# A change to a kernel

A Trainium2 kernel in raw Bass for eight cores. Each change is traced through the code before it is run; then its result is given, and at the end why.

## The inputs

From the reference program:

~~~python
D_MODEL = 1024
BATCH = 8
SEQ = 2048
DEPTH = 1
GDN_HEADS = 8
GDN_HEAD_DIM = 128
GDN_WIDTH = GDN_HEADS * GDN_HEAD_DIM
GDN_CONV = 4
CHUNK = 64
CONV_WIDTH = 1024
SHORT_CONV = 3
MIX_WIDTH = GDN_WIDTH + CONV_WIDTH
EPS = 1e-6
PROJ_SPLITS = (
    3 * GDN_WIDTH,
    GDN_WIDTH,
    GDN_HEADS,
    GDN_HEADS,
    CONV_WIDTH,
    CONV_WIDTH,
    CONV_WIDTH,
    CONV_WIDTH,
)
PROJ_WIDTH = sum(PROJ_SPLITS)
def setup_inputs(seed: int = 0) -> dict:
    key = jax.random.key(seed)
    ks = jax.random.split(key, 12)
    f32 = jnp.float32
    x = jax.random.normal(ks[0], (BATCH, SEQ, D_MODEL), f32)
    norm_in_w = 1.0 + 0.02 * jax.random.normal(ks[1], (DEPTH, D_MODEL), f32)
    w_in = jax.random.normal(ks[2], (DEPTH, D_MODEL, PROJ_WIDTH), f32) * D_MODEL ** -0.5
    conv_qkv_w = jax.random.normal(ks[3], (DEPTH, GDN_CONV, 3 * GDN_WIDTH), f32) * GDN_CONV ** -0.5
    A_log = jnp.log(jax.random.uniform(ks[4], (DEPTH, GDN_HEADS), f32, minval=1.0, maxval=16.0))
    dt = jnp.exp(jax.random.uniform(ks[5], (DEPTH, GDN_HEADS), f32,
                                    minval=math.log(1e-3), maxval=math.log(1e-1)))
    dt_bias = dt + jnp.log(-jnp.expm1(-dt))
    gdn_norm_w = 1.0 + 0.02 * jax.random.normal(ks[6], (DEPTH, GDN_HEAD_DIM), f32)
    conv_w = jax.random.normal(ks[7], (DEPTH, SHORT_CONV, CONV_WIDTH), f32) * SHORT_CONV ** -0.5
    conv_b = 0.01 * jax.random.normal(ks[8], (DEPTH, CONV_WIDTH), f32)
    w_out = jax.random.normal(ks[9], (DEPTH, MIX_WIDTH, D_MODEL), f32) * MIX_WIDTH ** -0.5
    final_norm_w = 1.0 + 0.02 * jax.random.normal(ks[10], (D_MODEL,), f32)
    return {"x": x, "norm_in_w": norm_in_w, "w_in": w_in, "conv_qkv_w": conv_qkv_w,
            "A_log": A_log, "dt_bias": dt_bias, "gdn_norm_w": gdn_norm_w,
            "conv_w": conv_w, "conv_b": conv_b, "w_out": w_out,
            "final_norm_w": final_norm_w}
~~~

## The kernel

This version passes the check below. Parts that the changes do not touch are left out, as marked.

~~~python
import numpy as np
from contextlib import ExitStack
import concourse.bass as bass
import concourse.mybir as mybir
from concourse.bass_utils import run_bass_kernel_spmd
F32 = mybir.dt.float32
BF16 = mybir.dt.bfloat16
F32R = mybir.dt.float32r
AF = mybir.ActivationFunctionType
ALU = mybir.AluOpType
L = 2048
D = 1024
NT = 16
EPS = 1e-6
NEG = -30000.0
NH = 8
NU = NH * 4
NXT = 6
T = 20.0
PROJ = {"k": 0.0, "q": 3.2, "v": 10.8}
CONV = {"k": 6.4, "q": 8.6, "v": 17.6}
Z_AT = 14.0
TURN_K, GRAM, QQ_AT, TURN_V = 11.0, 12.0, 17.2, 26.5
WINDOW = 25.0
SOLVE, BACK, SPREAD = 21.5, 33.0, 41.0
INV = {"Q": 44.6, "QT": 45.2, "Q2": 47.6, "QU": 48.2, "Q2T": 50.2, "Q2W": 52.4, "Q4T": 53.0, "Q4W": 55.8}
SCAN, TILE = 56.0, 5.0
OUT_AT, TURN_O = 87.4, 90.0
T_CONV = NU * T + 100.0
T_OUT = T_CONV + 128 * 2.0 + 10.0
def play(*streams):
    live = []
    for s in streams:
        at = next(s, None)
        if at is not None:
            live.append([at, len(live), s])
    while live:
        first = min(live, key=lambda e: (e[0], e[1]))
        at = next(first[2], None)
        if at is None:
            live.remove(first)
        else:
            first[0] = at
def bank_table():
    uses = []
    for n in range(NU):
        o = T * n
        for s in "kqv":
            uses.append((o + PROJ[s], o + PROJ[s] + 4.1, ("P" + s, n)))
            uses.append((o + CONV[s], o + CONV[s] + 3.2, ("C" + s, n)))
        uses.append((o + Z_AT, o + Z_AT + 4.5, ("Z", n)))
        uses.append((o + TURN_K, o + TURN_K + 1.5, ("KT", n)))
        uses.append((o + GRAM, o + GRAM + 3.4, ("G0", n)))
# ... lines 54 to 75 left out
BANKS = bank_table()
def chain_use(k, j, i):
    u = 12 * k + 3 * j + i
    return 5 + u % 2, u // 2
class Count:
    def __init__(self, sem):
        self.sem = sem
        self.n = 0
    def up(self, instruction):
        self.n += 1
        instruction.then_inc(self.sem, 1)
        return self.n
    def wait(self, engine):
        engine.wait_ge(self.sem, self.n)
def build_nc():
    nc = bass.Bass("TRN2", target_bir_lowering=False)
    def din(name, shape):
        return nc.dram_tensor(name, list(shape), F32, kind="ExternalInput").ap()
# ... lines 94 to 111 left out
    y_d = nc.dram_tensor("y", [L, D], F32, kind="ExternalOutput").ap()
    scr_g = nc.dram_tensor("scr_g", [NU, 512], F32, kind="Internal").ap()
    scr_x = nc.dram_tensor("scr_x", [2, 128, 512], F32, kind="Internal").ap()
    scr_uv = nc.dram_tensor("scr_uv", [2, 32, 512], F32, kind="Internal").ap()
# ... lines 116 to 118 left out
    def sb(name, shape, dt=F32):
        return es.enter_context(nc.sbuf_tensor("s_" + name, list(shape), dt))
    def sbe(name, shape, dt=F32):
        return esE.enter_context(nc.sbuf_tensor("s_" + name, list(shape), dt))
    def sbg(name, shape, dt=F32):
        return esG.enter_context(nc.sbuf_tensor("s_" + name, list(shape), dt))
    def sem(name):
        return es.enter_context(nc.semaphore(name))
# ... lines 127 to 130 left out
    identb = sb("identb", [128, 128], BF16)
    ltri = sb("ltri", [128, 128])
    ones = sb("ones", [128, 128])
    mneg = sb("mneg", [128, 128])
    offm = sb("offm", [128, 128])
    diagm = sb("diagm", [128, 128])
    id16 = sb("id16", [32, 16, 16])
    gnw = sb("gnw", [128, 1])
    cqw = sb("cqw", [128, 96])
# ... lines 140 to 147 left out
    PB = [es.enter_context(nc.psum_tensor(f"p_pb{i}", [128, 512], F32)) for i in range(8)]
# ... lines 149 to 158 left out
    kq = sbg("kq", [128, 4, 2, 512], F32R)
    Vs = sbg("Vs", [128, 3, 4, 128], F32R)
    AQ = sbg("AQ", [128, 4, 4, 128], F32R)
    Xoff = sbg("Xoff", [128, 2, 4, 128], F32R)
    Q1, Q1T, Q2, Q2T, Q4T = (sbg(n, [128, 4, 128], F32R) for n in ("Q1", "Q1T", "Q2", "Q2T", "Q4T"))
    xp = {s: sbg("xp" + s, [128, 515], F32R) for s in "kqv"}
    dg = {s: sbg("dg" + s, [128, 4, 128], F32R) for s in "kqv"}
    vT = sbg("vT", [128, 512], F32R)
    zs = sbg("zs", [128, NT, 128], BF16)
    gc = sbg("gc", [128, 8, NT])
# ... lines 169 to 174 left out
    Grow = [sbg(f"Grow{i}", [128, 512]) for i in range(2)]
    td = sbg("td", [128, 512])
# ... lines 177 to 188 left out
    junk2 = sbg("junk2", [128, 4, 128])
    junk4 = sbg("junk4", [128, 4, 128])
    Xf = sbg("Xf", [128, 4, 128], F32R)
    Xb = sbg("Xb", [32, 16, 16])
    Uw = sbg("Uw", [32, 16, 16])
    tw = sbg("tw", [32, 16, 16])
    UVb = sbg("UVb", [32, 16, 2, 16])
    UVc = sbg("UVc", [128, 4, 2, 16])
    UV = sbg("UV", [128, 2, 4, 128], F32R)
    W = [sbg(f"W{i}", [128, 4, 128], F32R) for i in range(2)]
    Ks = [sbg(f"Ks{i}", [128, 4, 128], F32R) for i in range(4)]
    zt = [sbg(f"zt{i}", [128, 128], F32R) for i in range(2)]
    yv = [sbg(f"yv{i}", [128, 128], F32R) for i in range(2)]
    Sst = [sbg(f"S{i}", [128, 128], F32R) for i in range(2)]
    Ob = [sbg(f"Ob{i}", [128, 4, 128]) for i in range(2)]
    ob = [sbg(f"ob{i}", [128, 4, 128], BF16) for i in range(2)]
    esG.close()
    mixC = sb("mixC", [128, 8, L], BF16)
    Csb = [sb(f"Csb{i}", [128, 512]) for i in range(2)]
# ... lines 208 to 218 left out
    id_in, nw_in, c_sp, c_pool = sem("id_in"), sem("nw_in"), sem("c_sp"), sem("c_pool")
# ... lines 220 to 222 left out
    fn_in = sem("fn_in")
    xr_in = [sem(f"xr_in{i}") for i in range(3)]
    y_out = [sem(f"y_out{i}") for i in range(3)]
    g_out, x_out, xb_in, uv_out, uv_in = (sem(n) for n in ("g_out", "x_out", "xb_in", "uv_out", "uv_in"))
    gr_in = [sem(f"gr_in{i}") for i in range(2)]
    idb_ok, idr_ok, ones_ok, ea_ok = (sem(n) for n in ("idb_ok", "idr_ok", "ones_ok", "ea_ok"))
    sq1_ok, ms1_ok, rs1_ok, hb_ok, hp_full, hTa_ok, hTd_ok = (
        sem(n) for n in ("sq1_ok", "ms1_ok", "rs1_ok", "hb_ok", "hp_full", "hTa_ok", "hTd_ok"))
    bg_mm, bg_ok, beta_ok, dt_ok, sp_ok, g3_ok, gc_mm, gc_ok, gt_mm, gt_ok, ec_all, nec_ok, dl_ok, ed_all = (
        sem(n) for n in ("bg_mm", "bg_ok", "beta_ok", "dt_ok", "sp_ok", "g3_ok", "gc_mm", "gc_ok", "gt_mm", "gt_ok",
                         "ec_all", "nec_ok", "dl_ok", "ed_all"))
    full = [sem(f"b{i}_full") for i in range(8)]
    read = [sem(f"b{i}_read") for i in range(8)]
    tail_ok, dg_ok = sem("tail_ok"), sem("dg_ok")
    td_ok, dm_ok, ec_ok, qc_ok, nk_ok, pk_ok, sk_ok, xoff_ok, uvb_ok, uv_ok, s0_ok, osq_ok, mo_ok, ro_ok, ob_ok = (
        sem(n) for n in ("td_ok", "dm_ok", "ec_ok", "qc_ok", "nk_ok", "pk_ok", "sk_ok", "xoff_ok", "uvb_ok", "uv_ok", "s0_ok",
                         "osq_ok", "mo_ok", "ro_ok", "ob_ok"))
    xp30_ok, acc3_ok, mixc_ok, sq3_ok, ms3_ok, rs3_ok, y_ok = (
        sem(n) for n in ("xp30_ok", "acc3_ok", "mixc_ok", "sq3_ok", "ms3_ok", "rs3_ok", "y_ok"))
    own_act, own_dve, own_pool = sem("own_act"), sem("own_dve"), sem("own_pool")
    N_SP = 16 * 11
    N_POOL = 16
    def blk(tb):
        return slice(tb * 512, (tb + 1) * 512)
    def tok(t):
        return slice(t * 128, (t + 1) * 128)
    def bank(key):
        return PB[BANKS[key][0]]
    def wait_full(h, key):
        b, i = BANKS[key]
        h.wait_ge(full[b], i + 1)
    def wait_read(h, key):
        b, i = BANKS[key]
        h.wait_ge(read[b], i + 1)
    def wait_free(h, key):
        b, i = BANKS[key]
        if i:
            h.wait_ge(read[b], i)
    def filled(key, instruction):
        instruction.then_inc(full[BANKS[key][0]], 1)
    def taken(key, instruction):
        instruction.then_inc(read[BANKS[key][0]], 1)
    def wait_chain_full(h, k, j, i):
        b, c = chain_use(k, j, i)
        h.wait_ge(full[b], c + 1)
    def wait_chain_read(h, k, j, i):
        b, c = chain_use(k, j, i)
        h.wait_ge(read[b], c + 1)
    def wait_chain_free(h, k, j, i):
        b, c = chain_use(k, j, i)
        if c:
            h.wait_ge(read[b], c)
    def wait_state(h, k, j):
        if k % 4 == 0 and j == 0:
            h.wait_ge(s0_ok, k // 4 + 1)
        elif j:
            wait_chain_read(h, k, j - 1, 2)
        else:
            wait_chain_read(h, k - 1, 3, 2)
    with nc.Block() as block:
        @block.sync
        def _(sp):
# ... lines 285 to 300 left out
            def decay_rows(n):
                if n >= 2:
                    yield T * (n - 2) + WINDOW + 1.0
                    sp.wait_ge(ec_ok, n - 1)
                else:
                    yield T * (n - 3)
                sp.dma_start(out=Grow[n % 2][:], in_=scr_g[n:n + 1, :].partition_broadcast(128)).then_inc(gr_in[n % 2], 16)
            def blocks(n):
                s = n % 2
                yield T * n + 16.8
                wait_read(sp, ("G0", n))
                wait_read(sp, ("G1", n))
                sp.dma_start(out=scr_x[s], in_=Xf[:].rearrange("p t n -> p (t n)").bitcast(F32)).then_inc(x_out, 16)
                yield T * n + 18.8
                sp.wait_ge(x_out, 16 * (n + 1))
                for t in range(4):
                    diag = bass.AP(scr_x.tensor, s * 65536 + t * 128, [[16 * 512 + 16, 8], [512, 16], [1, 16]])
                    sp.dma_start(out=Xb[t * 8:(t + 1) * 8], in_=diag).then_inc(xb_in, 16)
                yield T * n + BACK + 0.1
                sp.wait_ge(uvb_ok, n + 1)
                sp.dma_start(out=scr_uv[s], in_=UVb[:].rearrange("p a u b -> p (a u b)")).then_inc(uv_out, 16)
                yield T * n + BACK + 2.2
                sp.wait_ge(uv_out, 16 * (n + 1))
                if n:
                    sp.wait_ge(uv_ok, 2 * n)
                rows = bass.AP(scr_uv.tensor, s * 16384, [[32, 128], [4096, 4], [1, 32]])
                sp.dma_start(out=UVc[:].rearrange("p t u b -> p t (u b)"), in_=rows).then_inc(uv_in, 16)
            play(*[f(n) for n in range(NU) for f in (decay_rows, blocks)])
            wait_read(sp, ("TU", NU - 1))
            sp.dma_start(out=fnwb[:], in_=fnw_d.partition_broadcast(128)).then_inc(fn_in, 16)
            for t in range(2):
                sp.dma_start(out=xr[t][:], in_=x_d[tok(t), :]).then_inc(xr_in[t], 16)
            for t in range(NT):
                if t + 2 < NT:
# ... lines 335 to 343 left out
        def _(pool):
# ... lines 345 to 347 left out
            def load_w(n):
                if 2 <= n <= NH + 1:
                    wait_full(pool, ("Z", 4 * (n - 2) + 3))
                elif n > NH + 1:
                    wait_full(pool, ("c3", 4 * (n - 2 - NH) + 3))
                pool.dma_start(out=wbuf[n % 2][:], in_=wsg_d[n].rearrange("(c p) n -> p c n", p=128)).then_inc(
                    w_in[n % 2], 16)
            def taps(hd, s):
                g = "qkv".index(s) * 8 + hd
                for j in range(4):
                    i = pool.tensor_scalar(out=dg[s][:, j, :], in0=ident[:], scalar1=cqw[:, j * 24 + g:j * 24 + g + 1],
                                           scalar2=1.0, op0=ALU.mult, op1=ALU.mult)
                i.then_inc(dg_ok, 1)
            def heads(n):
                for s in "kqv":
                    yield T * n + CONV[s] + 2.4
                    wait_full(pool, ("C" + s, n))
                    if n % 4 == 3:
                        pool.memset(xp[s][:, 0:3].bitcast(F32), 0.0).then_inc(tail_ok, 1)
                        if n + 1 < NU:
                            taps(n // 4 + 1, s)
                    else:
                        pool.tensor_copy(out=xp[s][:, 0:3], in_=xp[s][:, 512:515].bitcast(F32)).then_inc(tail_ok, 1)
            def weights(n):
                yield T * n + 18.5
                if n % 4 == 3:
                    load_w(n // 4 + 2)
            def decay_matrix(n):
                hd, tg = divmod(n, 4)
                yield T * (n - 1) + 11.4
                pool.wait_ge(gr_in[n % 2], 16 * (n // 2 + 1))
                if n:
                    pool.wait_ge(dm_ok, n)
                else:
                    pool.wait_ge(gc_ok, 2)
                    pool.wait_ge(c_sp, N_SP)
                own.up(pool.tensor_tensor(out=td[:].rearrange("p (t n) -> p t n", t=4),
                                          in0=Grow[n % 2][:].rearrange("p (t n) -> p t n", t=4),
                                          in1=gc[:, hd, 4 * tg:4 * tg + 4].unsqueeze(2).to_broadcast([128, 4, 128]),
                                          op=ALU.subtract))
                yield T * (n - 1) + 11.5
                own.wait(pool)
                pool.tensor_tensor(out=td[:].rearrange("p (t n) -> p t n", t=4), in0=td[:].rearrange("p (t n) -> p t n", t=4),
                                   in1=mneg[:].unsqueeze(1).to_broadcast([128, 4, 128]), op=ALU.add).then_inc(td_ok, 1)
            def gram(n):
                if n % 4 == 0:
                    yield T * n + SCAN - 0.9
                    if n:
                        wait_chain_read(pool, n - 1, 3, 2)
                    pool.memset(Sst[0][:].bitcast(F32), 0.0).then_inc(s0_ok, 1)
            def parts(n):
# ... lines 399 to 401 left out
                if n >= 2:
                    wait_full(pool, ("QT", n - 2))
                pool.tensor_tensor(out=Xoff[:, n % 2, :, :], in0=Xf[:].bitcast(F32),
                                   in1=offm[:].unsqueeze(1).to_broadcast([128, 4, 128]), op=ALU.mult).then_inc(xoff_ok, 1)
                yield T * n + SOLVE
                if n:
                    pool.wait_ge(uv_out, 16 * n)
                own.up(pool.tensor_copy(out=Uw[:], in_=id16[:]))
                pool.wait_ge(xb_in, 64 * (n + 1))
                for i in range(15, 0, -1):
                    yield T * n + SOLVE + 0.75 * (16 - i)
                    own.wait(pool)
                    own.up(pool.tensor_tensor(out=tw[:, 0:i, i:16], in0=Xb[:, 0:i, i:i + 1].to_broadcast([32, i, 16 - i]),
                                              in1=Uw[:, i:i + 1, i:16].to_broadcast([32, i, 16 - i]), op=ALU.mult))
                    own.wait(pool)
                    own.up(pool.tensor_tensor(out=Uw[:, 0:i, i:16], in0=Uw[:, 0:i, i:16], in1=tw[:, 0:i, i:16],
                                              op=ALU.subtract))
                yield T * n + BACK
                own.wait(pool)
                pool.tensor_copy(out=UVb[:, :, 0, :], in_=Uw[:])
                pool.tensor_copy(out=UVb[:, :, 1, :], in_=Uw[:].rearrange("p a b -> p b a")).then_inc(uvb_ok, 1)
            def decayed(n):
                yield T * n + WINDOW + 2.5
                pool.wait_ge(ec_ok, n + 1)
                wait_read(pool, ("Cq", n))
                if n >= 3:
                    pool.wait_ge(full[7], n - 2)
                pool.tensor_tensor(out=qc[n % 3][:], in0=kq[:, n % 4, 1, :].bitcast(F32), in1=Ec[:],
                                   op=ALU.mult).then_inc(qc_ok, 1)
            load_w(0)
            load_w(1)
            pool.wait_ge(c_sp, N_SP)
            pool.wait_ge(id_in, 16)
            for s in "kqv":
                taps(0, s)
                pool.memset(xp[s][:, 0:3].bitcast(F32), 0.0).then_inc(tail_ok, 1)
            play(*[f(n) for n in range(NU) for f in (heads, weights, decay_matrix, gram, parts, decayed)])
            wait_read(pool, ("TU", NU - 1))
            for q4 in range(4):
                pool.dma_start(out=wo[:, q4 * 4:(q4 + 1) * 4, :],
# ... lines 442 to 462 left out
        def _(pe):
# ... lines 464 to 482 left out
            def decays():
                g3f = g3[:].rearrange("p h t -> p (h t)")
                yield 3.0
                pe.wait_ge(c_sp, N_SP)
                pe.wait_ge(ones_ok, 1)
                pe.wait_ge(g3_ok, 8)
                pe.matmul(PB[6][:, 0:128], lhsT=ltri[:], rhs=g3f, start=True, stop=True)
                pe.matmul(PB[6][:, 128:256], lhsT=ones[:], rhs=g3f, start=True, stop=True).then_inc(gc_mm, 1)
                yield 6.0
                pe.wait_ge(gc_ok, 2)
                pe.transpose(out=PB[7][:, 0:128], in_=gc[:].rearrange("p h t -> p (h t)"), identity=ident[:]).then_inc(gt_mm, 1)
            def project(n):
# ... lines 495 to 497 left out
                def projection(s):
                    key = ("P" + s, n)
                    for c in range(8):
                        yield T * n + PROJ[s] + 0.4 * c
                        if c == 0:
                            if s == "k" and tb == 0:
                                pe.wait_ge(w_in[hd % 2], 16 * (hd // 2 + 1))
                            wait_free(pe, key)
                        i = pe.matmul(bank(key)[:, :], lhsT=w[:, c, col[s]:col[s] + 128], rhs=hT[:, c, blk(tb)],
                                      start=(c == 0), stop=(c == 7))
                    filled(key, i)
                def conv(s):
                    key = ("C" + s, n)
                    for j in range(4):
                        yield T * n + CONV[s] + 0.55 * j
                        if j == 0:
                            pe.wait_ge(dg_ok, 3 * hd + "kqv".index(s) + 1)
                            pe.wait_ge(tail_ok, 3 * n + "kqv".index(s) + 1)
                            wait_read(pe, ("P" + s, n))
                            wait_free(pe, key)
                        i = pe.matmul(bank(key)[:, :], lhsT=dg[s][:, j, :], rhs=xp[s][:, j:j + 512], start=(j == 0), stop=(j == 3))
                    filled(key, i)
# ... lines 520 to 530 left out
                        i = pe.matmul(bank(key)[:, tok(tt)], lhsT=hT[:, c, tok(4 * tb + tt)], rhs=w[:, c, 384:512],
                                      start=(c == 0), stop=(c == 7))
                filled(key, i)
                yield from conv("v")
            def gram(n):
                r = n % 4
                yield T * n + TURN_K
                key = ("KT", n)
                wait_read(pe, ("Ck", n))
                wait_free(pe, key)
                for j in range(4):
                    i = pe.matmul(bank(key)[:, tok(j)], lhsT=kq[:, r, 0, tok(j)], rhs=identr[:], start=True, stop=True)
                filled(key, i)
                for half in range(2):
                    yield T * n + GRAM + 0.4 * half
                    key = ("G%d" % half, n)
                    if half == 0:
                        wait_read(pe, ("Cq", n))
                    wait_free(pe, key)
                    for jj in range(2):
                        j = tok(2 * half + jj)
                        i = pe.matmul(bank(key)[:, jj * 256:(jj + 1) * 256].rearrange("p (a n) -> p a n", a=2),
                                      lhsT=kq[:, r, 0, j], rhs=kq[:, r, :, j], start=True, stop=True)
                    filled(key, i)
                yield T * n + QQ_AT
                key = ("QQ", n)
                wait_free(pe, key)
                for j in range(4):
                    i = pe.matmul(bank(key)[:, tok(j)], lhsT=kq[:, r, 1, tok(j)], rhs=kq[:, r, 1, tok(j)], start=True, stop=True)
                filled(key, i)
                yield T * n + TURN_V
                key = ("VT", n)
                wait_read(pe, ("Cv", n))
                wait_free(pe, key)
                for j in range(4):
                    i = pe.matmul(bank(key)[:, tok(j)], lhsT=vT[:, tok(j)], rhs=identr[:], start=True, stop=True)
                filled(key, i)
            def invert(n):
                u, v, xo, w = UV[:, 0, :, :], UV[:, 1, :, :], Xoff[:, n % 2, :, :], W[n % 2]
                def four(name, left, right):
                    wait_free(pe, (name, n))
                    for j in range(4):
                        i = pe.matmul(bank((name, n))[:, tok(j)], lhsT=left[:, j, :], rhs=right[:, j, :], start=True, stop=True)
                    filled((name, n), i)
# ... lines 575 to 600 left out
            def scan(n):
                r = n % 4
                for j in range(4):
# ... lines 604 to 624 left out
                    if j == 0:
                        pe.wait_ge(qc_ok, n + 1)
                        if n:
                            pe.wait_ge(read[7], n)
                    pe.matmul(PB[7][:, tok(j)], lhsT=qc[n % 3][:, tok(j)], rhs=s[:], start=True, stop=False)
                    i = pe.matmul(PB[7][:, tok(j)], lhsT=AQ[:, r, j, :], rhs=yv[j % 2][:], start=False, stop=True)
                i.then_inc(full[7], 1)
            def turn(n):
                yield T * n + TURN_O
                key = ("TU", n)
                pv = bank(key)[:, 0:256].bitcast(BF16)
                pe.wait_ge(ob_ok, n + 1)
                wait_free(pe, key)
                for j in range(4):
                    i = pe.transpose(out=pv[:, tok(j)], in_=ob[n % 2][:, j, :], identity=identb[:])
                filled(key, i)
            play(decays(), *[f(n) for n in range(NU) for f in (project, gram, invert, scan, turn)])
            for c in range(8):
# ... lines 643 to 667 left out
        def _(act):
            own = Count(own_act)
            def squares(t):
                act.wait_ge(x_in[t % NXT], 16 * (t // NXT + 1))
                act.activation(out=junk[:], in_=xt[t % NXT][:], func=AF.Square, accum_out=st1[:, t, 0:1]).then_inc(sq1_ok, 1)
                act.wait_ge(ms1_ok, t + 1)
                own.up(act.activation(out=st1[:, t, 2:3], in_=st1[:, t, 1:2], func=AF.Ln))
                own.wait(act)
                act.activation(out=st1[:, t, 3:4], in_=st1[:, t, 2:3], func=AF.Exp, scale=-0.5).then_inc(rs1_ok, 1)
            def turned_in(t):
                pv = PB[t % 2][:, :].bitcast(BF16).rearrange("p (c n) -> p c n", c=8)
                act.wait_ge(hp_full, t + 1)
                act.copy(out=hT[:, 0:4, tok(t)], in_=pv[:, 0:4, :]).then_inc(hTa_ok, 1)
# ... lines 681 to 712 left out
            def project(n):
                r = n % 4
                def shifted(s):
                    wait_full(act, ("P" + s, n))
                    if n:
                        act.wait_ge(tail_ok, 3 * n + "kqv".index(s) + 1)
                    taken(("P" + s, n), act.copy(out=xp[s][:, 3:515], in_=bank(("P" + s, n))[:, :]))
# ... lines 720 to 737 left out
                if n >= 4:
                    act.wait_ge(ob_ok, n - 3)
                taken(("Z", n), act.activation(out=zs[:, 4 * r:4 * r + 4, :].rearrange("p a n -> p (a n)"),
                                               in_=bank(("Z", n))[:, :], func=AF.Silu))
                yield T * n + CONV["v"] + 2.3
                wait_full(act, ("Cv", n))
                if n:
                    wait_full(act, ("VT", n - 1))
                taken(("Cv", n), act.activation(out=vT[:], in_=bank(("Cv", n))[:, :], func=AF.Silu))
            def window(n):
                h = slice(4 * (n % 4), 4 * (n % 4) + 4)
                o = slice(4 * ((n - 3) % 4), 4 * ((n - 3) % 4) + 4)
                yield T * n + WINDOW if n >= 0 else 12.0
                if 0 <= n < NU:
                    act.wait_ge(nk_ok, 4 * (n + 1))
                    own.up(act.activation(out=sk[:, h], in_=nk[:, h], func=AF.Ln, bias=EPS))
                if n >= 3:
                    act.wait_ge(mo_ok, n - 2)
                    own.up(act.activation(out=ro[:, o], in_=mo[:, o], func=AF.Ln))
                if 0 <= n < NU:
                    own.wait(act)
                    act.activation(out=sk[:, h], in_=sk[:, h], func=AF.Exp, scale=0.5).then_inc(sk_ok, 1)
                if n >= 3:
                    own.wait(act)
                    act.activation(out=ro[:, o], in_=ro[:, o], func=AF.Exp, scale=-0.5).then_inc(ro_ok, 1)
                if n + 1 < NU:
                    act.wait_ge(td_ok, n + 2)
                    if n >= 1:
                        wait_read(act, ("G1", n - 1))
                    act.activation(out=Dm[(n + 1) % 2][:], in_=td[:], func=AF.Exp).then_inc(dm_ok, 1)
                if 0 <= n < NU:
                    act.wait_ge(gr_in[n % 2], 16 * (n // 2 + 1))
                    if n:
                        act.wait_ge(qc_ok, n)
                    act.activation(out=Ec[:], in_=Grow[n % 2][:], func=AF.Exp).then_inc(ec_ok, 1)
            def invert(n):
                for name, tile, at in (("Q", Q1, INV["Q"] + 0.8), ("QT", Q1T, INV["QT"] + 0.8), ("Q2", Q2, INV["Q2"] + 0.8),
                                       ("Q2T", Q2T, INV["Q2T"] + 0.7), ("Q4T", Q4T, INV["Q4T"] + 0.7)):
                    yield T * n + at
                    wait_full(act, (name, n))
                    taken((name, n), act.copy(out=tile[:].rearrange("p t n -> p (t n)"), in_=bank((name, n))[:, :]))
            def scan(n):
                r = n % 4
                for j in range(4):
# ... lines 782 to 784 left out
                    act.wait_ge(pk_ok, n + 1)
                    act.mul(out=yv[j % 2][:], in_=PB[b][:, 0:128], mul=pk[:, 4 * r + j:4 * r + j + 1]).then_inc(read[b], 1)
                yield T * n + SCAN + 20.0
                act.wait_ge(read[7], n + 1)
                for j in range(4):
                    act.activation(out=junk2[:, j, :], in_=Ob[n % 2][:, j, :], func=AF.Square,
                                   accum_out=so[:, 4 * r + j:4 * r + j + 1]).then_inc(osq_ok, 1)
            def turned(n):
                hd, tg = divmod(n, 4)
                yield T * n + TURN_O + 0.6
                wait_full(act, ("TU", n))
                taken(("TU", n), act.mul(out=mixT[:, hd, blk(tg)], in_=bank(("TU", n))[:, 0:256].bitcast(BF16), mul=gnw[:, 0:1]))
            play(*[window(n) for n in range(-1, NU + 3)], *[f(n) for n in range(NU) for f in (project, invert, scan, turned)])
# ... lines 798 to 819 left out
        def _(dve):
# ... lines 821 to 824 left out
            def squares(t):
                dve.wait_ge(sq1_ok, t + 1)
                dve.tensor_scalar(out=st1[:, t, 1:2], in0=st1[:, t, 0:1], scalar1=1.0 / D, scalar2=EPS, op0=ALU.mult,
                                  op1=ALU.add).then_inc(ms1_ok, 1)
            def turned_in(t):
                pv = PB[t % 2][:, :].bitcast(BF16).rearrange("p (c n) -> p c n", c=8)
                dve.wait_ge(hTa_ok, t + 1)
                dve.tensor_copy(out=hT[:, 4:8, tok(t)], in_=pv[:, 4:8, :]).then_inc(hTd_ok, 1)
# ... lines 833 to 923 left out
                dve.wait_ge(sk_ok, n + 1)
                taken(key, dve.tensor_tensor(out=Vs[:, n % 3, :, :], in0=bank(key)[:, :].rearrange("p (t n) -> p t n", t=4),
                                             in1=sk[:, h].unsqueeze(2).to_broadcast([128, 4, 128]), op=ALU.mult))
            def spread(n):
                for u in (1, 0):
                    yield T * n + SPREAD + 0.7 * (1 - u)
                    dve.wait_ge(uv_in, 16 * (n + 1))
                    if n:
                        wait_read(dve, ("QU", n - 1))
                    dve.tensor_tensor(out=UV[:, u, :, :].rearrange("p t (b n) -> p t b n", b=8),
                                      in0=UVc[:, :, u, :].unsqueeze(2).to_broadcast([128, 4, 8, 16]),
                                      in1=diagm[:].rearrange("p (b n) -> p b n", b=8).unsqueeze(1).to_broadcast([128, 4, 8, 16]),
                                      op=ALU.mult).then_inc(uv_ok, 1)
            def invert(n):
                w = W[n % 2][:].rearrange("p t n -> p (t n)")
                for name in ("QU", "Q2W", "Q4W"):
                    yield T * n + INV[name] + 0.7
                    wait_full(dve, (name, n))
                    if name == "QU":
                        taken((name, n), dve.tensor_tensor(out=w, in0=UV[:, 0, :, :].rearrange("p t n -> p (t n)").bitcast(F32),
                                                           in1=bank((name, n))[:, :], op=ALU.subtract))
                    else:
                        wait_read(dve, ("QU" if name == "Q2W" else "Q2W", n))
                        taken((name, n), dve.tensor_tensor(out=w, in0=w.bitcast(F32), in1=bank((name, n))[:, :], op=ALU.add))
            def scan(n):
                hd, r = divmod(n, 4)
                h = slice(4 * r, 4 * r + 4)
                for j in range(4):
# ... lines 952 to 958 left out
                    dve.scalar_tensor_tensor(out=zt[j % 2][:], in0=PB[b][:, 0:128], scalar=nec[:, hd, t:t + 1],
                                             in1=Vs[:, n % 3, j, :].bitcast(F32), op0=ALU.mult, op1=ALU.add).then_inc(read[b], 1)
                    yield at + 3.8
                    b, _ = chain_use(n, j, 2)
# ... lines 963 to 966 left out
                    dve.scalar_tensor_tensor(out=Sst[(t + 1) % 2][:], in0=Sst[t % 2][:].bitcast(F32), scalar=egl[:, hd, t:t + 1],
                                             in1=PB[b][:, 0:128], op0=ALU.mult, op1=ALU.add).then_inc(read[b], 1)
                yield T * n + SCAN + 19.2
                dve.wait_ge(full[7], n + 1)
                if n >= 2:
                    dve.wait_ge(ob_ok, n - 1)
                dve.tensor_copy(out=Ob[n % 2][:].rearrange("p t n -> p (t n)"), in_=PB[7][:, :]).then_inc(read[7], 1)
                yield T * n + SCAN + 22.5
                dve.wait_ge(osq_ok, 4 * (n + 1))
                own.wait(dve)
                dve.scalar_tensor_tensor(out=mo[:, h], in0=so[:, h], scalar=1.0 / 128, in1=eq[:, h], op0=ALU.mult,
                                         op1=ALU.add).then_inc(mo_ok, 1)
                yield T * n + OUT_AT
                dve.wait_ge(ro_ok, n + 1)
                wait_read(dve, ("Z", n))
                if n >= 2:
                    wait_full(dve, ("TU", n - 2))
                for j in range(4):
                    i = dve.scalar_tensor_tensor(out=ob[n % 2][:, j, :], in0=Ob[n % 2][:, j, :],
                                                 scalar=ro[:, 4 * r + j:4 * r + j + 1], in1=zs[:, 4 * r + j, :], op0=ALU.mult,
                                                 op1=ALU.mult)
                i.then_inc(ob_ok, 1)
            play(*[f(n) for n in range(NU) for f in (gram, spread, invert, scan)])
            for n in range(32):
                c, tb = divmod(n, 4)
                a = n % 2
# ... lines 993 to 1029 left out
_NC_CACHE = {}
def _host_layout(inputs):
# ... lines 1032 to 1034 left out
    for hd in range(8):
# ... lines 1036 to 1042 left out
    cqw = np.ascontiguousarray(np.asarray(inputs["conv_qkv_w"][0], dtype=f).reshape(4, 24, 128).transpose(2, 0, 1)).reshape(128, 96)
# ... lines 1044 to 1048 left out
    mneg = np.where(i[None, :] >= i[:, None], 0.0, NEG).astype(f)
    offm = (i[None, :] // 16 > i[:, None] // 16).astype(f)
    diagm = (i[None, :] // 16 == i[:, None] // 16).astype(f)
    id16 = np.tile(np.eye(16, dtype=f).reshape(1, 256), (32, 1))
    common = dict(
        wsg=wsg, wsm=wsm, wout=np.ascontiguousarray(inputs["w_out"][0], dtype=f),
        cqw=cqw, cw=cw, cb=cb,
# ... lines 1056 to 1063 left out
def kernel(**inputs):
    x = np.asarray(inputs["x"], dtype=np.float32)
    common = _host_layout(inputs)
    if "nc" not in _NC_CACHE:
        _NC_CACHE["nc"] = build_nc()
    nc = _NC_CACHE["nc"]
    in_maps = [dict(common, x=np.ascontiguousarray(x[b])) for b in range(8)]
    res = run_bass_kernel_spmd(nc, in_maps, core_ids=list(range(8)))
    return np.stack([np.asarray(r["y"], dtype=np.float32) for r in res.results], axis=0)
~~~

## The check

Each version is built for the chip and then run in the instruction-level simulator with its race detector on. The run must end, and the outputs must be finite and agree with the reference within bounds. A version can fail by a data race, a semaphore race, a deadlock, NaN or inf, wrong values, a read of memory that it has not written, or a refusal by the build. The simulator fills memory that was never written with NaN and refuses most reads of bytes that still belong to an earlier tile.

## Change 1, to the kernel above

~~~diff
--- before.py
+++ after.py
@@ -18,13 +18,13 @@
 NXT = 6
 T = 20.0
 PROJ = {"k": 0.0, "q": 3.2, "v": 10.8}
-CONV = {"k": 6.4, "q": 8.6, "v": 17.6}
+CONV = {"k": 6.4, "q": 8.6, "v": 16.0}
 Z_AT = 14.0
 TURN_K, GRAM, QQ_AT, TURN_V = 11.0, 12.0, 17.2, 26.5
 WINDOW = 25.0
-SOLVE, BACK, SPREAD = 21.5, 33.0, 41.0
-INV = {"Q": 44.6, "QT": 45.2, "Q2": 47.6, "QU": 48.2, "Q2T": 50.2, "Q2W": 52.4, "Q4T": 53.0, "Q4W": 55.8}
-SCAN, TILE = 56.0, 5.0
+SOLVE, BACK, SPREAD = 21.5, 37.5, 45.0
+INV = {"Q": 49.1, "QT": 49.7, "Q2": 52.1, "QU": 52.7, "Q2T": 54.7, "Q2W": 56.9, "Q4T": 57.5, "Q4W": 60.3}
+SCAN, TILE = 60.0, 5.0
 OUT_AT, TURN_O = 87.4, 90.0
 T_CONV = NU * T + 100.0
 T_OUT = T_CONV + 128 * 2.0 + 10.0
@@ -47,7 +47,8 @@
         o = T * n
         for s in "kqv":
             uses.append((o + PROJ[s], o + PROJ[s] + 4.1, ("P" + s, n)))
-            uses.append((o + CONV[s], o + CONV[s] + 3.2, ("C" + s, n)))
+            if s != "v":
+                uses.append((o + CONV[s], o + CONV[s] + 3.2, ("C" + s, n)))
         uses.append((o + Z_AT, o + Z_AT + 4.5, ("Z", n)))
         uses.append((o + TURN_K, o + TURN_K + 1.5, ("KT", n)))
         uses.append((o + GRAM, o + GRAM + 3.4, ("G0", n)))
@@ -161,8 +162,9 @@
     AQ = sbg("AQ", [128, 4, 4, 128], F32R)
     Xoff = sbg("Xoff", [128, 2, 4, 128], F32R)
     Q1, Q1T, Q2, Q2T, Q4T = (sbg(n, [128, 4, 128], F32R) for n in ("Q1", "Q1T", "Q2", "Q2T", "Q4T"))
-    xp = {s: sbg("xp" + s, [128, 515], F32R) for s in "kqv"}
-    dg = {s: sbg("dg" + s, [128, 4, 128], F32R) for s in "kqv"}
+    xp = {s: sbg("xp" + s, [128, 515], F32 if s == "v" else F32R) for s in "kqv"}
+    dg = {s: sbg("dg" + s, [128, 4, 128], F32R) for s in "kq"}
+    cv = sbg("cv", [128, 512])
     vT = sbg("vT", [128, 512], F32R)
     zs = sbg("zs", [128, NT, 128], BF16)
     gc = sbg("gc", [128, 8, NT])
@@ -189,10 +191,9 @@
     junk2 = sbg("junk2", [128, 4, 128])
     junk4 = sbg("junk4", [128, 4, 128])
     Xf = sbg("Xf", [128, 4, 128], F32R)
-    Xb = sbg("Xb", [32, 16, 16])
-    Uw = sbg("Uw", [32, 16, 16])
+    Xb = [sbg(f"Xb{i}", [32, 16, 16]) for i in range(2)]
     tw = sbg("tw", [32, 16, 16])
-    UVb = sbg("UVb", [32, 16, 2, 16])
+    UVb = [sbg(f"UVb{i}", [32, 16, 2, 16]) for i in range(2)]
     UVc = sbg("UVc", [128, 4, 2, 16])
     UV = sbg("UV", [128, 2, 4, 128], F32R)
     W = [sbg(f"W{i}", [128, 4, 128], F32R) for i in range(2)]
@@ -200,8 +201,8 @@
     zt = [sbg(f"zt{i}", [128, 128], F32R) for i in range(2)]
     yv = [sbg(f"yv{i}", [128, 128], F32R) for i in range(2)]
     Sst = [sbg(f"S{i}", [128, 128], F32R) for i in range(2)]
-    Ob = [sbg(f"Ob{i}", [128, 4, 128]) for i in range(2)]
-    ob = [sbg(f"ob{i}", [128, 4, 128], BF16) for i in range(2)]
+    Ob = sbg("Ob", [128, 4, 128])
+    ob = sbg("ob", [128, 4, 128], BF16)
     esG.close()
     mixC = sb("mixC", [128, 8, L], BF16)
     Csb = [sb(f"Csb{i}", [128, 512]) for i in range(2)]
@@ -223,7 +224,8 @@
     fn_in = sem("fn_in")
     xr_in = [sem(f"xr_in{i}") for i in range(3)]
     y_out = [sem(f"y_out{i}") for i in range(3)]
-    g_out, x_out, xb_in, uv_out, uv_in = (sem(n) for n in ("g_out", "x_out", "xb_in", "uv_out", "uv_in"))
+    g_out, x_out, uv_out, uv_in = (sem(n) for n in ("g_out", "x_out", "uv_out", "uv_in"))
+    xb_in = [sem(f"xb_in{i}") for i in range(2)]
     gr_in = [sem(f"gr_in{i}") for i in range(2)]
     idb_ok, idr_ok, ones_ok, ea_ok = (sem(n) for n in ("idb_ok", "idr_ok", "ones_ok", "ea_ok"))
     sq1_ok, ms1_ok, rs1_ok, hb_ok, hp_full, hTa_ok, hTd_ok = (
@@ -233,7 +235,7 @@
                          "ec_all", "nec_ok", "dl_ok", "ed_all"))
     full = [sem(f"b{i}_full") for i in range(8)]
     read = [sem(f"b{i}_read") for i in range(8)]
-    tail_ok, dg_ok = sem("tail_ok"), sem("dg_ok")
+    tail_ok, dg_ok, cv_ok, vt_ok = (sem(n) for n in ("tail_ok", "dg_ok", "cv_ok", "vt_ok"))
     td_ok, dm_ok, ec_ok, qc_ok, nk_ok, pk_ok, sk_ok, xoff_ok, uvb_ok, uv_ok, s0_ok, osq_ok, mo_ok, ro_ok, ob_ok = (
         sem(n) for n in ("td_ok", "dm_ok", "ec_ok", "qc_ok", "nk_ok", "pk_ok", "sk_ok", "xoff_ok", "uvb_ok", "uv_ok", "s0_ok",
                          "osq_ok", "mo_ok", "ro_ok", "ob_ok"))
@@ -312,14 +314,16 @@
                 wait_read(sp, ("G1", n))
                 sp.dma_start(out=scr_x[s], in_=Xf[:].rearrange("p t n -> p (t n)").bitcast(F32)).then_inc(x_out, 16)
                 yield T * n + 18.8
+                if n >= 2:
+                    sp.wait_ge(uvb_ok, n - 1)
                 sp.wait_ge(x_out, 16 * (n + 1))
                 for t in range(4):
                     diag = bass.AP(scr_x.tensor, s * 65536 + t * 128, [[16 * 512 + 16, 8], [512, 16], [1, 16]])
-                    sp.dma_start(out=Xb[t * 8:(t + 1) * 8], in_=diag).then_inc(xb_in, 16)
-                yield T * n + BACK + 0.1
+                    sp.dma_start(out=Xb[s][t * 8:(t + 1) * 8], in_=diag).then_inc(xb_in[s], 16)
+                yield T * n + BACK + 1.7
                 sp.wait_ge(uvb_ok, n + 1)
-                sp.dma_start(out=scr_uv[s], in_=UVb[:].rearrange("p a u b -> p (a u b)")).then_inc(uv_out, 16)
-                yield T * n + BACK + 2.2
+                sp.dma_start(out=scr_uv[s], in_=UVb[s][:].rearrange("p a u b -> p (a u b)")).then_inc(uv_out, 16)
+                yield T * n + BACK + 4.0
                 sp.wait_ge(uv_out, 16 * (n + 1))
                 if n:
                     sp.wait_ge(uv_ok, 2 * n)
@@ -360,11 +364,14 @@
                 i.then_inc(dg_ok, 1)
             def heads(n):
                 for s in "kqv":
-                    yield T * n + CONV[s] + 2.4
-                    wait_full(pool, ("C" + s, n))
+                    yield T * n + (20.0 if s == "v" else CONV[s] + 2.4)
+                    if s == "v":
+                        pool.wait_ge(cv_ok, 4 * (n + 1))
+                    else:
+                        wait_full(pool, ("C" + s, n))
                     if n % 4 == 3:
                         pool.memset(xp[s][:, 0:3].bitcast(F32), 0.0).then_inc(tail_ok, 1)
-                        if n + 1 < NU:
+                        if n + 1 < NU and s != "v":
                             taps(n // 4 + 1, s)
                     else:
                         pool.tensor_copy(out=xp[s][:, 0:3], in_=xp[s][:, 512:515].bitcast(F32)).then_inc(tail_ok, 1)
@@ -372,23 +379,6 @@
                 yield T * n + 18.5
                 if n % 4 == 3:
                     load_w(n // 4 + 2)
-            def decay_matrix(n):
-                hd, tg = divmod(n, 4)
-                yield T * (n - 1) + 11.4
-                pool.wait_ge(gr_in[n % 2], 16 * (n // 2 + 1))
-                if n:
-                    pool.wait_ge(dm_ok, n)
-                else:
-                    pool.wait_ge(gc_ok, 2)
-                    pool.wait_ge(c_sp, N_SP)
-                own.up(pool.tensor_tensor(out=td[:].rearrange("p (t n) -> p t n", t=4),
-                                          in0=Grow[n % 2][:].rearrange("p (t n) -> p t n", t=4),
-                                          in1=gc[:, hd, 4 * tg:4 * tg + 4].unsqueeze(2).to_broadcast([128, 4, 128]),
-                                          op=ALU.subtract))
-                yield T * (n - 1) + 11.5
-                own.wait(pool)
-                pool.tensor_tensor(out=td[:].rearrange("p (t n) -> p t n", t=4), in0=td[:].rearrange("p (t n) -> p t n", t=4),
-                                   in1=mneg[:].unsqueeze(1).to_broadcast([128, 4, 128]), op=ALU.add).then_inc(td_ok, 1)
             def gram(n):
                 if n % 4 == 0:
                     yield T * n + SCAN - 0.9
@@ -404,22 +394,22 @@
                 pool.tensor_tensor(out=Xoff[:, n % 2, :, :], in0=Xf[:].bitcast(F32),
                                    in1=offm[:].unsqueeze(1).to_broadcast([128, 4, 128]), op=ALU.mult).then_inc(xoff_ok, 1)
                 yield T * n + SOLVE
-                if n:
-                    pool.wait_ge(uv_out, 16 * n)
-                own.up(pool.tensor_copy(out=Uw[:], in_=id16[:]))
-                pool.wait_ge(xb_in, 64 * (n + 1))
+                x, u = Xb[n % 2], UVb[n % 2][:, :, 0, :]
+                if n >= 2:
+                    pool.wait_ge(uv_out, 16 * (n - 1))
+                own.up(pool.tensor_copy(out=u, in_=id16[:]))
+                pool.wait_ge(xb_in[n % 2], 64 * (n // 2 + 1))
                 for i in range(15, 0, -1):
-                    yield T * n + SOLVE + 0.75 * (16 - i)
+                    yield T * n + SOLVE + (16 - i)
                     own.wait(pool)
-                    own.up(pool.tensor_tensor(out=tw[:, 0:i, i:16], in0=Xb[:, 0:i, i:i + 1].to_broadcast([32, i, 16 - i]),
-                                              in1=Uw[:, i:i + 1, i:16].to_broadcast([32, i, 16 - i]), op=ALU.mult))
+                    own.up(pool.tensor_tensor(out=tw[:, 0:i, i:16], in0=x[:, 0:i, i:i + 1].to_broadcast([32, i, 16 - i]),
+                                              in1=u[:, i:i + 1, i:16].to_broadcast([32, i, 16 - i]), op=ALU.mult))
                     own.wait(pool)
-                    own.up(pool.tensor_tensor(out=Uw[:, 0:i, i:16], in0=Uw[:, 0:i, i:16], in1=tw[:, 0:i, i:16],
+                    own.up(pool.tensor_tensor(out=u[:, 0:i, i:16], in0=u[:, 0:i, i:16], in1=tw[:, 0:i, i:16],
                                               op=ALU.subtract))
                 yield T * n + BACK
                 own.wait(pool)
-                pool.tensor_copy(out=UVb[:, :, 0, :], in_=Uw[:])
-                pool.tensor_copy(out=UVb[:, :, 1, :], in_=Uw[:].rearrange("p a b -> p b a")).then_inc(uvb_ok, 1)
+                pool.tensor_copy(out=UVb[n % 2][:, :, 1, :], in_=u.rearrange("p a b -> p b a")).then_inc(uvb_ok, 1)
             def decayed(n):
                 yield T * n + WINDOW + 2.5
                 pool.wait_ge(ec_ok, n + 1)
@@ -433,9 +423,10 @@
             pool.wait_ge(c_sp, N_SP)
             pool.wait_ge(id_in, 16)
             for s in "kqv":
-                taps(0, s)
+                if s != "v":
+                    taps(0, s)
                 pool.memset(xp[s][:, 0:3].bitcast(F32), 0.0).then_inc(tail_ok, 1)
-            play(*[f(n) for n in range(NU) for f in (heads, weights, decay_matrix, gram, parts, decayed)])
+            play(*[f(n) for n in range(NU) for f in (heads, weights, gram, parts, decayed)])
             wait_read(pool, ("TU", NU - 1))
             for q4 in range(4):
                 pool.dma_start(out=wo[:, q4 * 4:(q4 + 1) * 4, :],
@@ -511,7 +502,7 @@
                     for j in range(4):
                         yield T * n + CONV[s] + 0.55 * j
                         if j == 0:
-                            pe.wait_ge(dg_ok, 3 * hd + "kqv".index(s) + 1)
+                            pe.wait_ge(dg_ok, 2 * hd + "kq".index(s) + 1)
                             pe.wait_ge(tail_ok, 3 * n + "kqv".index(s) + 1)
                             wait_read(pe, ("P" + s, n))
                             wait_free(pe, key)
@@ -531,7 +522,6 @@
                         i = pe.matmul(bank(key)[:, tok(tt)], lhsT=hT[:, c, tok(4 * tb + tt)], rhs=w[:, c, 384:512],
                                       start=(c == 0), stop=(c == 7))
                 filled(key, i)
-                yield from conv("v")
             def gram(n):
                 r = n % 4
                 yield T * n + TURN_K
@@ -560,7 +550,7 @@
                 filled(key, i)
                 yield T * n + TURN_V
                 key = ("VT", n)
-                wait_read(pe, ("Cv", n))
+                pe.wait_ge(vt_ok, n + 1)
                 wait_free(pe, key)
                 for j in range(4):
                     i = pe.matmul(bank(key)[:, tok(j)], lhsT=vT[:, tok(j)], rhs=identr[:], start=True, stop=True)
@@ -636,7 +626,7 @@
                 pe.wait_ge(ob_ok, n + 1)
                 wait_free(pe, key)
                 for j in range(4):
-                    i = pe.transpose(out=pv[:, tok(j)], in_=ob[n % 2][:, j, :], identity=identb[:])
+                    i = pe.transpose(out=pv[:, tok(j)], in_=ob[:, j, :], identity=identb[:])
                 filled(key, i)
             play(decays(), *[f(n) for n in range(NU) for f in (project, gram, invert, scan, turn)])
             for c in range(8):
@@ -739,11 +729,11 @@
                     act.wait_ge(ob_ok, n - 3)
                 taken(("Z", n), act.activation(out=zs[:, 4 * r:4 * r + 4, :].rearrange("p a n -> p (a n)"),
                                                in_=bank(("Z", n))[:, :], func=AF.Silu))
-                yield T * n + CONV["v"] + 2.3
-                wait_full(act, ("Cv", n))
+                yield T * n + 19.9
+                act.wait_ge(cv_ok, 4 * (n + 1))
                 if n:
                     wait_full(act, ("VT", n - 1))
-                taken(("Cv", n), act.activation(out=vT[:], in_=bank(("Cv", n))[:, :], func=AF.Silu))
+                act.activation(out=vT[:], in_=cv[:], func=AF.Silu).then_inc(vt_ok, 1)
             def window(n):
                 h = slice(4 * (n % 4), 4 * (n % 4) + 4)
                 o = slice(4 * ((n - 3) % 4), 4 * ((n - 3) % 4) + 4)
@@ -787,7 +777,7 @@
                 yield T * n + SCAN + 20.0
                 act.wait_ge(read[7], n + 1)
                 for j in range(4):
-                    act.activation(out=junk2[:, j, :], in_=Ob[n % 2][:, j, :], func=AF.Square,
+                    act.activation(out=junk2[:, j, :], in_=Ob[:, j, :], func=AF.Square,
                                    accum_out=so[:, 4 * r + j:4 * r + j + 1]).then_inc(osq_ok, 1)
             def turned(n):
                 hd, tg = divmod(n, 4)
@@ -924,6 +914,32 @@
                 dve.wait_ge(sk_ok, n + 1)
                 taken(key, dve.tensor_tensor(out=Vs[:, n % 3, :, :], in0=bank(key)[:, :].rearrange("p (t n) -> p t n", t=4),
                                              in1=sk[:, h].unsqueeze(2).to_broadcast([128, 4, 128]), op=ALU.mult))
+            def conv_v(n):
+                hd = n // 4
+                for j in (3, 2, 1, 0):
+                    yield T * n + CONV["v"] + 0.9 * (3 - j)
+                    w = cqw[:, j * 24 + 16 + hd:j * 24 + 17 + hd]
+                    if j == 3:
+                        wait_read(dve, ("Pv", n))
+                        dve.wait_ge(tail_ok, 3 * n + 3)
+                        if n:
+                            dve.wait_ge(vt_ok, n)
+                        dve.tensor_scalar(out=cv[:], in0=xp["v"][:, 3:515], scalar1=w, scalar2=None, op0=ALU.mult).then_inc(cv_ok, 1)
+                    else:
+                        dve.wait_ge(cv_ok, 4 * n + 3 - j)
+                        dve.scalar_tensor_tensor(out=cv[:], in0=xp["v"][:, j:j + 512], scalar=w, in1=cv[:], op0=ALU.mult,
+                                                 op1=ALU.add).then_inc(cv_ok, 1)
+            def decay_matrix(n):
+                hd, tg = divmod(n, 4)
+                yield T * (n - 1) + 11.4
+                dve.wait_ge(gr_in[n % 2], 16 * (n // 2 + 1))
+                if n:
+                    dve.wait_ge(dm_ok, n)
+                for j in range(4):
+                    i = dve.scalar_tensor_tensor(out=td[:, tok(j)], in0=Grow[n % 2][:, tok(j)],
+                                                 scalar=gc[:, hd, 4 * tg + j:4 * tg + j + 1], in1=mneg[:], op0=ALU.subtract,
+                                                 op1=ALU.add)
+                i.then_inc(td_ok, 1)
             def spread(n):
                 for u in (1, 0):
                     yield T * n + SPREAD + 0.7 * (1 - u)
@@ -968,9 +984,9 @@
                                              in1=PB[b][:, 0:128], op0=ALU.mult, op1=ALU.add).then_inc(read[b], 1)
                 yield T * n + SCAN + 19.2
                 dve.wait_ge(full[7], n + 1)
-                if n >= 2:
-                    dve.wait_ge(ob_ok, n - 1)
-                dve.tensor_copy(out=Ob[n % 2][:].rearrange("p t n -> p (t n)"), in_=PB[7][:, :]).then_inc(read[7], 1)
+                if n:
+                    dve.wait_ge(ob_ok, n)
+                dve.tensor_copy(out=Ob[:].rearrange("p t n -> p (t n)"), in_=PB[7][:, :]).then_inc(read[7], 1)
                 yield T * n + SCAN + 22.5
                 dve.wait_ge(osq_ok, 4 * (n + 1))
                 own.wait(dve)
@@ -979,14 +995,14 @@
                 yield T * n + OUT_AT
                 dve.wait_ge(ro_ok, n + 1)
                 wait_read(dve, ("Z", n))
-                if n >= 2:
-                    wait_full(dve, ("TU", n - 2))
-                for j in range(4):
-                    i = dve.scalar_tensor_tensor(out=ob[n % 2][:, j, :], in0=Ob[n % 2][:, j, :],
+                if n:
+                    wait_full(dve, ("TU", n - 1))
+                for j in range(4):
+                    i = dve.scalar_tensor_tensor(out=ob[:, j, :], in0=Ob[:, j, :],
                                                  scalar=ro[:, 4 * r + j:4 * r + j + 1], in1=zs[:, 4 * r + j, :], op0=ALU.mult,
                                                  op1=ALU.mult)
                 i.then_inc(ob_ok, 1)
-            play(*[f(n) for n in range(NU) for f in (gram, spread, invert, scan)])
+            play(*[f(n) for n in range(NU) for f in (conv_v, gram, decay_matrix, spread, invert, scan)])
             for n in range(32):
                 c, tb = divmod(n, 4)
                 a = n % 2
~~~

### Trace

1. The hunks, in order.
   - Timing: CONV v moves to 16.0. BACK and SPREAD move by 4.5 and 4.0, INV by 4.5, SCAN by 4.0.
   - Bank table: the "Cv" use goes.
   - SBUF: `xp["v"]` is F32, `dg["v"]` goes, `cv` arrives. Xb and UVb become pairs, Uw goes, Ob and ob become single.
   - Semaphores: `xb_in` is a pair; `cv_ok` and `vt_ok` are new.
   - SP: new `uvb_ok` wait, slotted Xb/UVb, later yields.
   - Pool: the v tail waits on `cv_ok`, v taps go, `decay_matrix` goes, the solve works in UVb half 0.
   - PE: `dg_ok` is counted by two, conv v goes, VT waits `vt_ok`, turn reads single `ob`.
   - ACT: `vT` comes from `cv`; squares read single Ob.
   - DVE: `conv_v` and `decay_matrix` arrive; Ob and ob waits are tightened.

2. Space per partition. Gone: dg v 2048, Uw 1024, Ob 2048, ob 1024, together 6144 bytes. Added: cv 2048, Xb 1024, UVb 2048, together 5120. The total shrinks.

3. Tap counts. Pool runs `taps(0, s)` for k and q, so `dg_ok` is 2. PE waits `2 * hd + "kq".index(s) + 1`: 1 and 2 for head 0, 15 and 16 for head 7. Pool adds k then q at n=3, 7, ..., 27, so 16 is reached. No user of `dg["v"]` remains in the printed lines.

4. Tails. Three initial memsets give `tail_ok` 3, then k, q, v of each n at 8.8, 11.0 and 20.0, before the next k at 28.8. For n=1, v needs 6, which is the v tail of n=0. That tail waited `cv_ok` 4, so all four DVE taps had finished reading `xp["v"]` when ACT overwrites it. DVE waits `wait_read(dve, ("Pv", n))`, so columns 3:515 are written, and `tail_ok` 3n+3 covers columns 0:3.

5. The `cv` chain. For n=0: the j=3 write makes `cv_ok` 1; j=2 waits 1, j=1 waits 2, j=0 waits 3, and the end is 4. ACT waits 4(n+1), reads `cv` and gives `vt_ok` n+1. The next j=3 waits `vt_ok` n, so for n=1 it waits 1. For n=31 the counts are 125 to 128. Each in-place step waits for its predecessor, which the Trainium skill's VectorE page requires for a same-engine read after write. `vT` is overwritten only after VT n-1 is full, and PE waits `vt_ok` n+1 before VT. The weight column `j * 24 + 16 + hd` equals the former `"qkv".index("v") * 8 + hd`. The operands are fp32 SBUF with a [P,1] scalar, legal for VectorE. `cqw` was loaded before Pool's first taps, and `tail_ok` 3 follows those waits.

6. Did moving `decay_matrix` lose `gc_ok` 2 and `c_sp`? DVE still waits `gr_in`. For n=0 that row comes from scr_g; PE's transpose of `gc` waits `gc_ok` 2, and before it PE waited `c_sp` N_SP. The path from the transpose to scr_g is in unseen lines, but the rows are made from that transpose, so `gc` and `mneg` are ordered through it. DVE reaches this at -8.6. PE reaches the transpose at 6.0 with only first-use banks of k and q in front, so no printed dependency runs back to DVE's loop.

7. td and Grow reuse. td(n) waits `dm_ok` n, the Exp that read td(n-1). For n=1 DVE stands at 11.4 while ACT's window(-1) stands at 12.0. ACT's printed work before that is on k and q, whose producers are PE and Pool, not later DVE work, so the inversion does not close a cycle. SP refills `Grow[n % 2]` after `ec_ok` n-1. ACT issues that Ec(n-2) after Dm(n-1), which waited `td_ok` n, so td(n-2) had also read the slot. The four column blocks are disjoint, and VectorE is a strict FIFO by the skill's TensorE page, with the increment on the last.

8. Xb slots. For n=2, SP waits `uvb_ok` 1 before refilling Xb[0], so solve 0 is complete. `xb_in[s]` counts 64(n//2+1): n=0 and 1 need 64, n=2 needs 128, n=31 needs 1024. DMAs of n+2 start after Pool consumed those of n, so two fills never share a count. scr_x[0] is rewritten at 56.8, after SP waited `uvb_ok` 1 at 39.2, which follows the diagonal reads.

9. UVb slots. Pool waits `uv_out` 16(n-1) from n=2: 16 for n=2, when UVb[0] has gone out. SP waits each `uv_out` at 41.5 before the next is issued at 59.2, so the count is unambiguous. In the solve, every write to `u` or `tw` takes `own.up` and the next op takes `own.wait`, including before the transposed copy. GpSimd cores are not a barrier to each other, but these waits supply it. The last copy reads half 0 and writes half 1, then `uvb_ok` tells SP both are there. Half 0 is filled from id16 first, so nothing unwritten is read.

10. Order across queues. Solve n spans 21.5 to 36.5, copy at 37.5; solve n+1 starts at 41.5, so `tw` is free. SP sends at 39.2 and fetches rows at 41.5; spread runs at 45.0 and 45.7; Q starts at 49.1. Pool's v tail at 20.0 follows DVE's 18.7, ACT's 19.9 precedes VT at 26.5. Each producer is earlier on its own list.

11. INV moved 4.5 but SCAN 4.0: PE's Q4W now sits at 60.3, after SCAN 60.0, where it was 55.8 against 56.0. If scan's first step waited on Q4W before that matmul was issued, PE would block itself. The lines are left out in scan; only the later products plausibly need W (DVE's state step is at +3.8). This stays open, without evidence for a fault.

12. Single Ob and ob. The copy into Ob waits `ob_ok` n, so ob(n-1) has read it, at Tn+67.4 against the copy at Tn+79.2. ACT's squares precede ob(n) through osq, mo and ro. ob(n) waits TU n-1 full, issued by PE at Tn+70.0, before 87.4; for n=1 that is TU 0. Mean work at 82.5 precedes window(n+3) at 85.0.

13. Bank space: removing Cv only frees intervals, while the INV uses move; the allocator is left out in bank_table.

14. Weighing. The riskiest new access is DVE's read of `gc` and `mneg` without its own wait in the printed lines, closed by `dve.wait_ge(gr_in[n % 2], 16 * (n // 2 + 1))`. What remains is step 11's possible deadlock and the unseen bank allocation. The printed lines show consistent counts and orders, so a pass is forecast.

Verdict before the run: it passes the check (chance of passing: 77 in 100).

### Result

The version passed the check. It also gave the right result on a Trainium2 chip.

## Why change 1 passed

A near version failed with a semaphore race:

~~~text
SemaphoreRace: SP (I-104) increments semaphore 125:xb_in from 64 to 80 and is not ordered after Pool (I-703)'s wait for it >= 64, which can be met by SP (I-94) (incremented it to 16), SP (I-95) (incremented it to 32), SP (I-96) (incremented it to 48), SP (I-97) (incremented it to 64) and also by SP (I-95) (incremented it to 32), SP (I-96) (incremented it to 48), SP (I-97) (incremented it to 64) and this update: on hardware the wait may pass after either.
~~~

From that version to this one:

~~~diff
--- before.py
+++ after.py
@@ -225,5 +225,6 @@
     xr_in = [sem(f"xr_in{i}") for i in range(3)]
     y_out = [sem(f"y_out{i}") for i in range(3)]
-    g_out, x_out, xb_in, uv_out, uv_in = (sem(n) for n in ("g_out", "x_out", "xb_in", "uv_out", "uv_in"))
+    g_out, x_out, uv_out, uv_in = (sem(n) for n in ("g_out", "x_out", "uv_out", "uv_in"))
+    xb_in = [sem(f"xb_in{i}") for i in range(2)]
     gr_in = [sem(f"gr_in{i}") for i in range(2)]
     idb_ok, idr_ok, ones_ok, ea_ok = (sem(n) for n in ("idb_ok", "idr_ok", "ones_ok", "ea_ok"))
@@ -319,5 +320,5 @@
                 for t in range(4):
                     diag = bass.AP(scr_x.tensor, s * 65536 + t * 128, [[16 * 512 + 16, 8], [512, 16], [1, 16]])
-                    sp.dma_start(out=Xb[s][t * 8:(t + 1) * 8], in_=diag).then_inc(xb_in, 16)
+                    sp.dma_start(out=Xb[s][t * 8:(t + 1) * 8], in_=diag).then_inc(xb_in[s], 16)
                 yield T * n + BACK + 1.7
                 sp.wait_ge(uvb_ok, n + 1)
@@ -398,5 +399,5 @@
                     pool.wait_ge(uv_out, 16 * (n - 1))
                 own.up(pool.tensor_copy(out=u, in_=id16[:]))
-                pool.wait_ge(xb_in, 64 * (n + 1))
+                pool.wait_ge(xb_in[n % 2], 64 * (n // 2 + 1))
                 for i in range(15, 0, -1):
                     yield T * n + SOLVE + (16 - i)
~~~

The fault of the near version is in the semaphore that counts the loads into the two Xb slots. In the kernel before the change one semaphore was safe because of order on SP. The wait `sp.wait_ge(uvb_ok, n + 1)` for n stood at T\*n + 33.1, before the block loads of n+1 at T\*n + 38.8, and `uvb_ok` comes after Pool's wait on `xb_in`.

This change moves that wait to `BACK + 1.7`, T\*n + 39.2, behind those loads. Two sets of four DMAs can then be in flight together. In the near version they share `xb_in`. Pool's wait for 64 can be met by SP I-94 to I-97, or by I-95 to I-97 plus I-104, which the message counts from 64 to 80. The first load of n = 0 might then be unlanded when Pool reads `Xb[0]`.

The message shows the fault and the Trainium skill's DMA page has the rule: two DMAs in flight on one semaphore can fill each other's count, so the page advises one semaphore per in-flight slot.

The passing version uses `xb_in[s]` and waits `64 * (n // 2 + 1)`: units 0 and 1 each need 64, on different semaphores. Unit 2 reuses slot 0 only after SP's `uvb_ok` wait for 1, which follows Pool's wait for unit 0. So no other increment can meet a wait.

The trace in hindsight. The forecast was right. Step 8 decided it: it counted 64, 64, 128 and 1024 on the paired semaphores and tied the refill by n+2 to `uvb_ok`. It did not say that the moved `BACK` wait is what made the pair necessary. Step 6 leans on unseen lines for the path from the transpose to `scr_g`, and steps 11 and 13 on unseen lines in scan and the bank table; the run shows no deadlock, race or refusal from these.

To carry over. When a buffer is doubled and a consumer wait moves behind the next slot's DMA issue, check whether the semaphore counting those DMAs must be split per slot too, by asking which increments could meet each wait.
